# A change to a kernel

A Trainium2 kernel in raw Bass. Each change is traced through the code before it is run; then its result is given, and at the end why.

## The inputs

From the reference program:

~~~python
D_MODEL = 1024
BATCH = 1
SEQ = 1024
DEPTH = 1
RWKV_HEADS = 8
RWKV_HEAD_DIM = 64
RWKV_DIM = RWKV_HEADS * RWKV_HEAD_DIM
DECAY_LORA = 64
ICLR_LORA = 64
GATE_LORA = 128
RWKV_GN_EPS = 64e-5
FOX_HEADS = 8
FOX_HEAD_DIM = 64
FOX_DIM = FOX_HEADS * FOX_HEAD_DIM
Q_BLOCK = 128
SSM_HEADS = 16
SSM_HEAD_DIM = 64
SSM_DIM = SSM_HEADS * SSM_HEAD_DIM
SSM_GROUPS = 2
SSM_STATE = 128
CONV_WIDTH = 4
SSD_CHUNK = 128
SSM_CONV_DIM = SSM_DIM + 2 * SSM_GROUPS * SSM_STATE
NORM_EPS = 1e-5
N_BRANCHES = 3
RWKV_COLS = 3 * RWKV_DIM + DECAY_LORA + ICLR_LORA + GATE_LORA
FOX_COLS = 3 * FOX_DIM + FOX_HEADS
SSM_COLS = SSM_DIM + SSM_CONV_DIM + SSM_HEADS
GATE_COLS = N_BRANCHES * D_MODEL
OFF_FOX = RWKV_COLS
OFF_SSM = OFF_FOX + FOX_COLS
OFF_GATE = OFF_SSM + SSM_COLS
IN_COLS = OFF_GATE + GATE_COLS
N_EXPERTS = 32
N_EXPERT_GROUPS = 4
EXPERTS_PER_GROUP = N_EXPERTS // N_EXPERT_GROUPS
TOP_K = 2
D_EXPERT = 512
DISPATCH_BLOCK = 128
DEEPNORM_ALPHA = (2 * DEPTH) ** 0.25
~~~

The reference program's inputs, by name, type and shape:

~~~text
x: float32 [1, 1024, 1024]
w_in: float32 [1, 1024, 8984]
rwkv_mu: float32 [1, 1792]
rwkv_w0: float32 [1, 512]
rwkv_w_up: float32 [1, 64, 512]
rwkv_a0: float32 [1, 512]
rwkv_a_up: float32 [1, 64, 512]
rwkv_g_up: float32 [1, 128, 512]
rwkv_k_k: float32 [1, 512]
rwkv_k_a: float32 [1, 512]
rwkv_r_k: float32 [1, 512]
rwkv_gn_g: float32 [1, 512]
rwkv_gn_b: float32 [1, 512]
fox_f_bias: float32 [1, 8]
ssm_conv_w: float32 [1, 4, 1536]
ssm_conv_b: float32 [1, 1536]
ssm_dt_bias: float32 [1, 16]
ssm_a_log: float32 [1, 16]
ssm_d: float32 [1, 16]
ssm_norm_g: float32 [1, 1024]
gate_bias: float32 [1, 3, 1024]
w_br_rwkv: float32 [1, 512, 1024]
w_br_fox: float32 [1, 512, 1024]
w_br_ssm: float32 [1, 1024, 1024]
w_out: float32 [1, 1024, 1024]
ln1_g: float32 [1, 1024]
ln1_b: float32 [1, 1024]
router_w: float32 [1024, 32]
router_bias: float32 [32]
exp_w_gate: float32 [1, 32, 1024, 512]
exp_w_up: float32 [1, 32, 1024, 512]
exp_w_down: float32 [1, 32, 512, 1024]
ln2_g: float32 [1, 1024]
ln2_b: float32 [1, 1024]
~~~

## The kernel

This version passes the check below. Parts that the changes do not touch are left out, as marked.

~~~python
from contextlib import ExitStack
import numpy as np
import concourse.bass as bass
from concourse import mybir
F32 = mybir.dt.float32
F32R = mybir.dt.float32r
BF16 = mybir.dt.bfloat16
I32 = mybir.dt.int32
U32 = mybir.dt.uint32
ALU = mybir.AluOpType
ACT = mybir.ActivationFunctionType
AX = mybir.AxisListType
P = 128
# ... lines 14 to 16 left out
NT = T // P
HALF = 512
RH, HD = 8, 64
RT = RH * HD // P
FH = 8
SH, SG, SN = 16, 2, 128
ST = SH * HD // P
# ... lines 24 to 26 left out
DE = 512
FF = DE // P
# ... lines 29 to 40 left out
GATES_IN_SI = [3 * KD - 2, 3 * KD - 1]
GATES_IN_RI, GATES_IN_RC, GATE_IN_FA, GATE_IN_RO = [KD + 5, KD + 6], [KD + 7], KD + 4, KD + 3
# ... lines 43 to 99 left out
    def sb(self, name, shape, dt=F32):
        return self.ctx.enter_context(self.nc.sbuf_tensor(f"{self.stage}_sb_{name}", shape, dt))
# ... lines 102 to 130 left out
def split(eng, high, low, full, rounded, count, done, stood):
# ... lines 132 to 134 left out
    eng.tensor_tensor(low, full, high, ALU.subtract).then_inc(done, 1)
class SplitWeights:
# ... lines 137 to 150 left out
    def cut(self, pool, t, b):
        pool.wait_ge(self.used, t + 1)
        pool.wait_ge(self.loaded, t * 16 + 16)
        split(pool, self.high[b][:, :, :], self.low[b][:, :, :], self.full[:, :, :], self.rounded, t + 1, self.ready,
              self.stood)
# ... lines 156 to 158 left out
class HalvedWeights:
# ... lines 160 to 175 left out
    def cut(self, pool, t, j):
        n = 2 * t + j
        if t >= 2:
            pool.wait_ge(self.used, t - 1)
        pool.wait_ge(self.loaded, n * 16 + 16)
        at = slice(j * self.HK, (j + 1) * self.HK)
        split(pool, self.high[t % 2][:, at, :], self.low[t % 2][:, at, :], self.full[:, :, :], self.rounded, n + 1, self.ready,
              self.stood)
# ... lines 184 to 186 left out
class UnitWeights:
# ... lines 188 to 202 left out
    def cut(self, pool, u, j):
        pool.wait_ge(self.used, u - 1)
        pool.wait_ge(self.loaded, u * 16 + 16)
        split(pool, self.high[j][:, :, :], self.low[j][:, :, :], self.full[:, :, :], self.rounded, u + 1, self.ready, self.stood)
# ... lines 207 to 261 left out
def rwkv_inputs(nc, k):
    with Space(nc, "ri") as s:
# ... lines 264 to 306 left out
        with s.block() as block:
# ... lines 308 to 524 left out
            def _(act):
# ... lines 526 to 544 left out
                def sigmoids(i):
# ... lines 546 to 548 left out
                    nc.scalar.activation(sg, flat(ps_x), ACT.Sigmoid, bias=col(k, "w0", i)).then_inc(sg_ready, 1)
# ... lines 550 to 552 left out
                    nc.scalar.activation(rate, flat(ps_t), ACT.Sigmoid, bias=col(k, "a0", i)).then_inc(rate_ready, 1)
# ... lines 554 to 564 left out
                for i in range(RT):
# ... lines 566 to 578 left out
                    nc.scalar.activation(e_pos, cc, ACT.Exp, scale=-KAPPA).then_inc(exps_ready, 1)
                    act.wait_ge(exps_ready, 4 * i + 1)
                    nc.scalar.activation(e_neg, cc, ACT.Exp, scale=KAPPA).then_inc(exps_ready, 1)
                    nc.scalar.activation(e_ex, cx, ACT.Exp, scale=-KAPPA).then_inc(exps_ready, 1)
                    nc.scalar.activation(k.decays[:, i, :], span[:, :], ACT.Exp, scale=-KAPPA).then_inc(exps_ready, 1)
# ... lines 584 to 588 left out
                    nc.scalar.activation(sq[:, :], sq[:, :], ACT.Exp, scale=-0.5).then_inc(norm_ready, 1)
# ... lines 590 to 623 left out
                def keep_ahead(n, ps, to):
                    act.wait_ge(projected, GATE_AT + n + 1)
                    nc.scalar.activation(to, flat(ps), ACT.Sigmoid, bias=col(k, "gate_bias", ahead[n])).then_inc(ahead_kept, 1)
# ... lines 627 to 710 left out
def rwkv_chunks(nc, k):
    with Space(nc, "rc") as s:
# ... lines 713 to 716 left out
        gate = k.room[:, KD + 1, :]
# ... lines 718 to 727 left out
        ps_p, ps_y = s.ps("p", [P, HALF]), s.ps("y", [P, HALF])
# ... lines 729 to 756 left out
        with s.block() as block:
# ... lines 758 to 789 left out
            def _(pe):
                mm = nc.tensor.matmul
# ... lines 792 to 911 left out
            def _(dve):
# ... lines 913 to 918 left out
                def step(front, back):
# ... lines 920 to 930 left out
                    if back is not None:
                        bc, bb = back[0], back[1]
                        dve.wait_ge(s_done, bc + 1)
                        tt(state[1 - bb][:, :, :], ps_p[:, 0:RT * HD].rearrange("p (t d) -> p t d", d=HD),
                           k.decays[:, :, bass.ds(bc, 1)].to_broadcast([P, RT, HD]), ALU.mult).then_inc(s_scaled, 1)
# ... lines 936 to 945 left out
            def _(act):
                copy = nc.scalar.copy
                def through(back, n):
# ... lines 949 to 953 left out
                    elif n == 1:
                        act.wait_ge(u_done, bc + 1)
                        copy(u[:, :, :].rearrange(flat), ps_y[:, :]).then_inc(u_copied, 1)
# ... lines 957 to 977 left out
                def keep_gate(c):
# ... lines 979 to 982 left out
                    nc.scalar.activation(gate, ps_g[:, :, :].rearrange("p a b -> p (a b)"), ACT.Sigmoid,
                                         bias=col(k, "gate_bias", g)).then_inc(gate_kept, 1)
                    act.wait_ge(gate_kept, c + 1)
                    act.dma_start(k.gates_d[bass.ds(g, 1)].rearrange("o p t -> (o p) t"), gate).then_inc(gate_out, 16)
# ... lines 987 to 1003 left out
def rwkv_merge(nc, k):
    with Space(nc, "ro") as s:
# ... lines 1006 to 1008 left out
        eps = s.sb("eps", [P, 1])
# ... lines 1010 to 1012 left out
        gate = [k.room[:, KD + b, :] for b in range(2)]
# ... lines 1014 to 1030 left out
        with s.block() as block:
            @block.sync
            def _(sp):
# ... lines 1034 to 1041 left out
                def gates(i):
                    if i >= 2:
                        sp.wait_ge(merged, i - 1)
                    sp.dma_start(gate[i % 2], k.gates_d[i]).then_inc(gate_loaded[i % 2], 16)
# ... lines 1046 to 1124 left out
            def _(act):
# ... lines 1126 to 1129 left out
                for i in range(RT):
# ... lines 1131 to 1142 left out
                    nc.scalar.activation(sd[i % 2][:, :], sd[i % 2][:, :], ACT.Exp, scale=-0.5).then_inc(sd_ready, 1)
# ... lines 1144 to 1153 left out
            def _(dve):
                nc.vector.memset(eps[:, :], RWKV_EPS).then_inc(eps_set, 1)
# ... lines 1156 to 1162 left out
                def remain(i):
                    dve.wait_ge(o_rounded, i + 1)
                    nc.vector.tensor_tensor(low_o[:, i, :], k.rwkv_oT[:, i, :], high_o[:, i, :], ALU.subtract).then_inc(o_ready, 1)
# ... lines 1166 to 1182 left out
                for i in range(KD):
# ... lines 1184 to 1187 left out
                    nc.vector.tensor_tensor(k.merged[:, i, :], gate[i % 2], flat(ps_m[i % 2]), ALU.mult).then_inc(merged, 1)
                dve.wait_ge(merged, KD)
DT_AT, SMALL = 32, 48
def fox_project(nc, k):
    with Space(nc, "fp") as s:
# ... lines 1193 to 1201 left out
        bias, a_exp = s.sb("bias", [SMALL, 1]), s.sb("a_exp", [SMALL, 1])
# ... lines 1203 to 1223 left out
        with s.block() as block:
            @block.sync
            def _(sp):
# ... lines 1227 to 1229 left out
                sp.dma_start(bias[fs, :], k.f_bias).then_inc(bias_in, 16)
                sp.dma_start(bias[ds, :], k.dt_bias).then_inc(bias_in, 16)
# ... lines 1232 to 1289 left out
            def _(act):
# ... lines 1291 to 1297 left out
                nc.scalar.activation(ln[:, :], ab[:, :], ACT.Exp).then_inc(log_done, 1)
                act.wait_ge(log_done, 1)
                nc.scalar.activation(ln[:, :], ln[:, :], ACT.Ln, bias=1.0).then_inc(log_done, 1)
                act.wait_ge(bias_in, 48)
                nc.scalar.activation(a_exp[ds, :], a_exp[ds, :], ACT.Exp).then_inc(a_ready, 1)
# ... lines 1303 to 1305 left out
                nc.scalar.activation(ln[ds, :], sums[ds, :], ACT.Exp).then_inc(grown, 1)
# ... lines 1307 to 1312 left out
                nc.scalar.activation(k.dec[:, :, :], k.dec[:, :, :], ACT.Exp).then_inc(dec_ready, 1)
                nc.scalar.activation(k.end[:, :, :], ps_end, ACT.Exp).then_inc(dec_ready, 1)
                act.wait_ge(dec_ready, 2)
            @block.gpsimd
            def _(pool):
# ... lines 1318 to 1320 left out
                for t in range(2, 2 * pairs):
                    w.cut(pool, t, t % 2)
# ... lines 1323 to 1326 left out
                w.cut(pool, 2 * pairs, 0)
                pool.wait_ge(w.ready, 2 * pairs + 2)
            @block.vector
            def _(dve):
# ... lines 1331 to 1333 left out
                v.memset(bias[:, :], 0.0).then_inc(cleared, 1)
                v.memset(a_exp[:, :], 0.0).then_inc(cleared, 1)
                v.tensor_copy(last_row[:, :], mat(k, "ident")[:, P - 1:P].to_broadcast([P, P])).then_inc(row_ready, 1)
                def keep_low(n):
                    dve.wait_ge(copied, n + 1)
                    dve.wait_ge(stored[n % 2], 32 * (n // 2) + 32)
                    v.scalar_tensor_tensor(qk_low[n % 2][:, :], ps[n % 2][:, :, :].rearrange("p a b -> p (a b)"),
                                           HD ** -0.5 if n < pairs else 1.0, qk_high[n % 2][:, :], ALU.mult, ALU.subtract
# ... lines 1342 to 1348 left out
                link(v.tensor_scalar(raw[:, :], ps_s[0:SMALL, :, :].rearrange("p a b -> p (a b)"), bias[:, :], None, ALU.add))
# ... lines 1350 to 1359 left out
                link(v.tensor_tensor(raw[fs, :], raw[fs, :], ln[fs, :], ALU.subtract))
# ... lines 1361 to 1364 left out
                v.tensor_tensor(c_low[:, :], sums[fs, :], c_high[:, :], ALU.subtract).then_inc(c_ready, 1)
# ... lines 1366 to 1369 left out
                for n, t in ((0, k.dt_tok), (1, k.cums_tok)):
                    v.tensor_copy(t[:, :, :], ps_tok[:, :, n * SH:(n + 1) * SH]).then_inc(tok_copied, 1)
                dve.wait_ge(tok_copied, 2)
                dve.wait_ge(end_done, 1)
                v.tensor_tensor(k.dec[:, :, :], ps_end, k.cums_tok[:, :, :], ALU.subtract).then_inc(dec_arg, 1)
                dve.wait_ge(dec_arg, 1)
def fox_attend(nc, k):
    with Space(nc, "fa") as s:
# ... lines 1378 to 1390 left out
        gate = w[:, :, :].rearrange("p a c -> p (a c)")
# ... lines 1392 to 1417 left out
        with s.block() as block:
# ... lines 1419 to 1437 left out
            def _(pe):
# ... lines 1439 to 1441 left out
                mm = nc.tensor.matmul
                pe.wait_ge(consts, 6)
                def score(h, b, n):
# ... lines 1445 to 1448 left out
                    for lo in range(0, end, HALF):
                        hi = min(lo + HALF, end)
                        mm(ps_s[n % 2][:, lo:hi], q_both[b][:, q:q + P], k_high[b][:, lo:hi], start=True, stop=False,
                           skip_group_check=True)
                        mm(ps_s[n % 2][:, lo:hi], q_high[b][:, q:q + P], k_low[b][:, lo:hi], start=False, stop=(hi < end),
                           skip_group_check=True)
                    mm(ps_s[n % 2][:, q:q + P], eye[:, :], far[:, :], start=False, stop=True,
# ... lines 1456 to 1468 left out
                def times_v(h, b, n):
# ... lines 1470 to 1476 left out
                    for j in range(i + 1):
                        for a in range(P // QW):
                            qs = slice(a * QW, (a + 1) * QW)
                            m = mm(ps_o[n % 2][qs, 0:HD], pt[n % 2][:, j, qs], v_now[b][:, j, :],
# ... lines 1481 to 1508 left out
            def _(act):
# ... lines 1510 to 1512 left out
                nc.scalar.activation(gate, ps_t[:, :, :].rearrange("p c t -> p (c t)"), ACT.Sigmoid,
                                     bias=col(k, "gate_bias", GATE_IN_FA)).then_inc(gate_kept, 1)
                act.wait_ge(gate_kept, 1)
                act.dma_start(k.gates_d[GATE_IN_FA], gate).then_inc(gate_out, 16)
# ... lines 1517 to 1521 left out
                def head(h, b):
                    for n in range(NT):
# ... lines 1524 to 1531 left out
                        nc.scalar.activation(p[n % 2][:, 0:end], ps_s[n % 2][:, 0:end], ACT.Exp, bias=neg_max[n % 2][:, :],
# ... lines 1533 to 1559 left out
                nc.vector.tensor_scalar(far[:, :], mat(k, "before"), NEG, None, ALU.mult).then_inc(consts, 1)
# ... lines 1561 to 1604 left out
def ssm_inputs(nc, k):
    with Space(nc, "si") as s:
# ... lines 1607 to 1617 left out
        n_turned = NCONV - SG
# ... lines 1619 to 1624 left out
        with s.block() as block:
# ... lines 1626 to 1659 left out
            def _(act):
# ... lines 1661 to 1668 left out
                def body(t, b, turn):
# ... lines 1670 to 1675 left out
                    if turn and isinstance(t, int):
                        act.wait_ge(turned, t + 3)
                        nc.scalar.copy(k.ssm_tok[:, :, bass.ts(t, P)], ps_t[:, :, :]).then_inc(turn_copied, 1)
# ... lines 1679 to 1683 left out
                nc.scalar.activation(out[0][:, :], ps[0][:, :, :].rearrange("p a b -> p (a b)"), ACT.Sigmoid,
                                     bias=col(k, "gate_bias", GATES_IN_SI[0])).then_inc(gate_kept, 1)
# ... lines 1686 to 1689 left out
            def _(pool):
# ... lines 1691 to 1695 left out
                w.cut(pool, 1, 1)
                with pool.Fori(0, NCONV // 2 - 1) as i:
                    for b in range(2):
                        w.cut(pool, 2 * i + b + 2, b)
                        keep(2 * i + b, b)
                w.cut(pool, NCONV, 0)
                keep(NCONV - 2, 0)
                w.cut(pool, NCONV + 1, 1)
                keep(NCONV - 1, 1)
                w.cut(pool, NCONV + 2, 0)
# ... lines 1706 to 1708 left out
            def _(dve):
# ... lines 1710 to 1725 left out
                def scale(t):
                    dve.wait_ge(turned, t + 3)
                    x = ps_t[:, :, :].rearrange("p c (h d) -> p c h d", d=HD)
                    dt = k.dt_tok[:, :, bass.ts(t, 2)].unsqueeze(3).to_broadcast([P, NT, 2, HD])
                    nc.vector.tensor_tensor(k.ssm_tok[:, :, bass.ts(t, P)].rearrange("p c (h d) -> p c h d", d=HD), x, dt,
# ... lines 1731 to 1741 left out
                for t in range(ST + 1, NCONV):
                    body(t, t % 2, True)
def ssm_mix(nc, k):
    PAIRS, PER = SH // 2, ST // SG
    with Space(nc, "sm") as s:
        lm = [k.mixer_oT[:, b, :].rearrange("p (c t) -> p c t", t=P) for b in range(2)]
        grow = k.mixer_oT[:, 2, :]
# ... lines 1749 to 1764 stand in the diff
        def y(i):
            return k.ssm[:, i, :]
        def flat(p):
            return p[:, :, :].rearrange("p a b -> p (a b)")
        def adds_before(i):
            return i // PER * (PER - 2) + max(0, min(i % PER, PER - 1) - 1)
        with s.block() as block:
            @block.sync
# ... lines 1773 to 1779 stand in the diff
                    if i >= 1:
                        sp.wait_ge(grow_added, i)
                    for n in range(2):
                        sp.dma_start(grow[n * HD:(n + 1) * HD, :], k.ssm_c[1, 2 * i + n:2 * i + n + 1, :].partition_broadcast(HD)
                                     ).then_inc(grow_in, 16)
                w.start(sp)
                rows(0)
                rows(1)
                growth(0)
                w.load(sp, k, 1, 0, T_Z + 1)
                w.load(sp, k, 1, 1, T_Z + 1)
                for i in range(PAIRS):
                    tile = T_Z + i + 2 if i + 2 < PAIRS else T_GATE + 2 * KD
                    if i + 2 <= PAIRS:
                        w.load(sp, k, i + 2, 0, tile)
# ... lines 1795 to 1803 stand in the diff
                for g, ps in ((0, ps_y), (1, ps_f)):
                    for c in range(NT):
                        q = slice(c * P, (c + 1) * P)
                        m = mm(ps[:, c, :], k.ssm[:, ST + g, q], k.ssm[:, ST + SG + g, q], start=True, stop=True)
                    m.then_inc(cb_done, 1)
                def gate(i, half):
                    if i >= 1:
                        pe.wait_ge(silu_done, i)
                    else:
                        pe.wait_ge(ahead_kept, 1)
                    m = w.project(nc, k, ps_z, i, (half,))
                    if half == 1:
                        m.then_inc(z_done, 1)
                def states(i):
                    g = i // PER
                    pe.wait_ge(xd_ready, i + 1)
                    if i >= 1:
                        pe.wait_ge(st_ready, i)
                    if i == PER + 1:
                        pe.wait_ge(root_done, 1)
                    for c in range(NT - 1):
                        m = mm(ps_d[:, c, :], k.ssm_tok[:, c, SH * HD + g * SN:SH * HD + (g + 1) * SN], xd[:, c, :],
                               start=True, stop=True)
                    m.then_inc(d_done, 1)
                def carried(i):
                    g = i // PER
                    pe.wait_ge(st_ready, i + 1)
                    if i == 0:
                        pe.wait_ge(cb_masked, SG)
                    else:
                        pe.wait_ge(carried_grown, i)
# ... lines 1835 to 1850 stand in the diff
                    pe.wait_ge(squared, PER * (g + 1))
                    pe.wait_ge(st_ready, min(PER * (g + 1) + 1, PAIRS))
                    for half in range(2):
                        at = slice(half * HALF, (half + 1) * HALF)
                        out = flat(ps_d)[:, at]
                        mm(out, mat(k, "ones"), acc[:, at], start=True, stop=False)
                        m = mm(out, mat(k, "ones"), zs[:, at], start=False, stop=True)
                    m.then_inc(summed, 1)
                for i in range(PAIRS):
                    gate(i, 0)
# ... lines 1861 to 1879 stand in the diff
                        j = (i - 1) % PER
                        if j == 0:
                            act.wait_ge(squared, i)
                        elif j < PER - 1:
                            act.wait_ge(acc_added, adds_before(i))
                        else:
                            act.wait_ge(summed, i // PER)
                    else:
                        act.wait_ge(ahead_out, 16)
                    nc.scalar.activation(zs[:, :], flat(ps_z), ACT.Silu).then_inc(silu_done, 1)
                def square(i):
                    act.wait_ge(gated, i + 1)
                    if i == PER:
                        act.wait_ge(normed, PER)
                    to = acc if i % PER == 0 else zs
                    nc.scalar.activation(to[:, :], y(i), ACT.Square).then_inc(squared, 1)
                def root(g):
                    act.wait_ge(summed, g + 1)
                    nc.scalar.activation(acc[:, :], flat(ps_d), ACT.Ln, bias=eps[:, :], scale=1.0 / (PER * P)
                                         ).then_inc(root_done, 1)
                    act.wait_ge(root_done, g + 1)
                    nc.scalar.activation(acc[:, :], acc[:, :], ACT.Exp, scale=-0.5).then_inc(inv_done, 1)
                nc.scalar.activation(zs[:, :], flat(ps_z), ACT.Sigmoid, bias=col(k, "gate_bias", GATES_IN_SI[1])
                                     ).then_inc(ahead_kept, 1)
# ... lines 1904 to 1918 stand in the diff
                def mask(h):
                    pool.wait_ge(l_ready, h + 1)
                    pool.wait_ge(cb_masked, SG)
                    tt(lm[h % 2][:, :, :], lm[h % 2][:, :, :], cb[:, h // (SH // SG)], ALU.mult).then_inc(m_ready, 1)
                def add(i):
                    if i % PER in (1, 2):
                        pool.wait_ge(squared, i + 1)
                        if i % PER == 2:
# ... lines 1927 to 1945 stand in the diff
                                    ALU.mult).then_inc(cb_masked, 1)
                def scale_x(i):
                    if i >= 1:
                        dve.wait_ge(d_done, i)
                    for n in range(2):
                        h = 2 * i + n
# ... lines 1952 to 1963 stand in the diff
                        dve.wait_ge(carried_done, i)
                    v.tensor_copy(st[:, 1, :], ps_d[:, 0, :]).then_inc(link_s, 1)
                    for c in range(1, NT - 1):
                        dve.wait_ge(link_s, i * (2 * NT - 5) + 2 * c - 1)
                        for n in range(2):
                            q = slice(n * HD, (n + 1) * HD)
                            m = v.scalar_tensor_tensor(st[:, c + 1, q], st[:, c, q], k.end[:, c, 2 * i + n:2 * i + n + 1],
                                                       ps_d[:, c, q], ALU.mult, ALU.add)
                            if c < NT - 2:
                                m.then_inc(link_s, 1)
                    m.then_inc(st_ready, 1)
                def grown(i):
                    dve.wait_ge(carried_done, i + 1)
# ... lines 1977 to 1983 stand in the diff
                    v.tensor_tensor(y(i)[:, P:T], y(i)[:, P:T], grow[:, P:T], ALU.add).then_inc(grow_added, 1)
                def gate(i):
                    dve.wait_ge(silu_done, i + 1)
                    dve.wait_ge(grow_added, i + 1)
                    v.tensor_tensor(y(i), y(i), zs[:, :], ALU.mult).then_inc(gated, 1)
                def norm(g):
                    dve.wait_ge(inv_done, g + 1)
                    dve.wait_ge(squared, PER * (g + 1))
                    for j in range(PER):
# ... lines 1993 to 2012 stand in the diff
                dve.wait_ge(grow_added, PAIRS)
def merge_branch(nc, k, n, made):
    n_c, at, o = RT, n * RT, k.mixer_oT
    with Space(nc, f"mg{n}") as s:
        w_b = s.sb("w_b", [P, RT, P])
        high_b, low_b = ([s.sb(f"{m}_b{b}", [P, RT, P], F32R) for b in range(2)] for m in ("high", "low"))
        high_o, low_o = ([t[:, c, :] for c in range(RT)] for t in (s.sb("high_o", [P, RT, T], F32R),
                                                                  s.sb("low_o", [P, RT, T], F32R)))
        gate = k.room[:, KD, :]
# ... lines 2022 to 2038 left out
        with s.block() as block:
# ... lines 2040 to 2060 left out
            def _(pool):
                def cut(i, b):
                    if 1 <= i < n_own:
                        w.cut(pool, i, b)
                    pool.wait_ge(b_done, i + 1)
                    pool.wait_ge(b_in, i * 16 + 16)
                    split(pool, high_b[b][:, :, :], low_b[b][:, :, :], w_b[:, :, :], b_rounded, i + 1, b_ready, b_stood)
                tiles(pool, cut)
                pool.wait_ge(g_done, n_own + 2)
                w.cut(pool, n_own, 0)
# ... lines 2071 to 2091 left out
            def _(act):
                act.sem_inc(g_ready, 2)
                def sigmoid(i, b):
# ... lines 2095 to 2098 left out
                    nc.scalar.activation(gate, flat(ps_g[b]), ACT.Sigmoid, bias=col(k, "gate_bias", i + n * KD)
# ... lines 2100 to 2113 left out
            def _(dve):
                dve.sem_inc(termed, 2)
                dve.sem_inc(merged, 2)
                for c in range(n_c):
                    dve.wait_ge(o_rounded, c + 1)
                    nc.vector.tensor_tensor(low_o[c], o[:, c, :], high_o[c], ALU.subtract).then_inc(o_ready, 1)
                dve.wait_ge(before_in, 16)
                def term(i, b):
                    if i < n_own:
                        g = gate
# ... lines 2124 to 2139 left out
def merge_ssm(nc, k):
    gates = [k.mixer_oT[:, c, :] for c in range(RT)] + [k.ssm[:, ST + c, :] for c in range(NCONV - ST)]
    with Space(nc, "mg2") as s:
# ... lines 2143 to 2148 left out
        PER = ST // SG
        last, eps = k.ssm[:, ST - 1, :], s.sb("eps", [P, 1])
# ... lines 2151 to 2154 left out
        with s.block() as block:
# ... lines 2156 to 2166 left out
            def _(pool):
                for t in range(1, n_own + KD):
                    w.cut(pool, t, t % 2)
# ... lines 2170 to 2201 left out
            def _(act):
# ... lines 2203 to 2209 left out
                nc.scalar.activation(k.ssm_acc[:, :], flat(ps[3]), ACT.Ln, bias=eps[:, :], scale=1.0 / (PER * P)
                                     ).then_inc(root_done, 1)
                act.wait_ge(root_done, 1)
                nc.scalar.activation(k.ssm_acc[:, :], k.ssm_acc[:, :], ACT.Exp, scale=-0.5).then_inc(inv_done, 1)
                for i in range(n_own):
                    act.wait_ge(used, i + 3)
                    nc.scalar.activation(gates[i], flat(ps[i % 4]), ACT.Sigmoid, bias=col(k, "gate_bias", 2 * KD + i)
                                         ).then_inc(gate_kept, 1)
                    if i == n_own - 2:
                        act.wait_ge(used, n_own + 2)
                        act.wait_ge(normed, PER)
# ... lines 2221 to 2223 left out
            def _(dve):
                nc.vector.memset(eps[:, :], NORM_EPS).then_inc(eps_set, 1)
# ... lines 2226 to 2228 left out
                for t in range(PER, ST):
                    nc.vector.scalar_tensor_tensor(k.ssm[:, t, :], k.ssm[:, t, :], col(k, "norm_g", t), k.ssm_acc[:, :],
                                                   ALU.mult, ALU.mult).then_inc(normed, 1)
                dve.wait_ge(normed, PER)
                for c in range(ST):
                    dve.wait_ge(o_rounded, c + 1)
                    nc.vector.tensor_tensor(k.x_low[:, c, :], k.ssm[:, c, :], k.x_high[:, c, :], ALU.subtract).then_inc(o_ready, 1)
# ... lines 2236 to 2249 left out
def layer_norm(nc, dve, link, r, out, ln, mv, stats, sd, halves, stood, aggregated, wait_root):
# ... lines 2251 to 2256 left out
    link(v.scalar_tensor_tensor(r[:, :], r[:, :], mv[:, 0:1], ln[:, 0, :], ALU.subtract, ALU.mult))
# ... lines 2258 to 2260 left out
def choose_experts(nc, k, link, bias, grids, rows, lo, hi):
    v, n_t = nc.vector, hi - lo
    tt, ts = v.tensor_tensor, v.tensor_scalar
    idx_of, cand, eq, sel, oh1, oh2 = (t[:, lo:hi, :] for t in (*grids, k.sel, *k.chosen))
    best, first, score, g1 = (t[:, 0:n_t * EG] for t in rows)
    def first_of_max(values, index, n, width, one_hot, value, take_out=None):
        shape = [P, n, width]
        link(v.tensor_reduce(value, values, AX.X, ALU.max))
        link(tt(one_hot, values, value.unsqueeze(2).to_broadcast(shape), ALU.is_lt))
        link(v.scalar_tensor_tensor(one_hot, one_hot, float(P), index, ALU.mult, ALU.add))
        link(v.tensor_reduce(first[:, 0:n], one_hot, AX.X, ALU.min))
        link(tt(one_hot, index, first[:, 0:n].unsqueeze(2).to_broadcast(shape), ALU.is_equal))
# ... lines 2273 to 2276 left out
    link(tt(sel, k.aff[:, lo:hi, :], bias[:, :].unsqueeze(1).to_broadcast([P, n_t, E]), ALU.add))
# ... lines 2278 to 2284 left out
    link(v.tensor_copy(by_group(eq), score.unsqueeze(2).to_broadcast([P, n_t * EG, EPG])))
    link(tt(cand, sel, eq, ALU.mult))
    link(ts(eq, eq, 1.0, -NEG, ALU.subtract, ALU.mult))
# ... lines 2288 to 2290 left out
def out_project(nc, k):
    with Space(nc, "op") as s:
# ... lines 2293 to 2301 left out
        stats, mv, sd, eps = s.sb("stats", [P, 2, 6]), s.sb("mv", [P, 2]), s.sb("sd", [P, 1]), s.sb("eps", [P, 1])
# ... lines 2303 to 2324 left out
        with s.block() as block:
# ... lines 2326 to 2357 left out
            def _(pe):
                mm = nc.tensor.matmul
# ... lines 2360 to 2379 left out
                def logits(t, b):
                    pe.wait_ge(turn_copied, t + 3)
                    pe.wait_ge(logits_copied, t + 1)
                    for c in range(KD):
                        m = mm(ps_l[b][:, 0:E], xt[b][:, c, :], w_r[:, c, :], start=(c == 0), stop=(c == KD - 1))
# ... lines 2385 to 2403 left out
                for n in range(IDLE_PRODUCTS):
                    mm(ps[0][:, n % 2, :], high[1][:, n % KD, :], w_high[:, n % KD, 0:HALF], start=True, stop=True)
# ... lines 2406 to 2408 left out
            def _(act):
# ... lines 2410 to 2417 left out
                def root(t):
                    act.wait_ge(aggregated, t + 1)
                    nc.scalar.activation(sd[:, :], mv[:, 1:2], ACT.Sqrt, bias=eps[:, :]).then_inc(root_done, 1)
# ... lines 2421 to 2428 left out
                root(0)
                root(1)
# ... lines 2431 to 2434 left out
                with act.Fori(1, NT // 2 - 1) as i:
                    for b in range(2):
                        root(2 * i + b)
# ... lines 2438 to 2445 left out
                nc.scalar.activation(warm[:, :], eps[:, :], ACT.Sqrt).then_inc(table_in, 1)
# ... lines 2447 to 2450 left out
                nc.scalar.activation(warm[:, :], eps[:, :], ACT.Sigmoid).then_inc(table_in, 1)
# ... lines 2452 to 2457 left out
            def _(dve):
                v = nc.vector
                v.memset(eps[:, :], LN_EPS).then_inc(eps_set, 1)
# ... lines 2461 to 2469 left out
                for n in range(KD // 2):
                    at = slice(2 * n, 2 * n + 2)
                    dve.wait_ge(w_rounded, n + 1)
                    v.tensor_tensor(w_low[:, at, :], w_parts[n], w_high[:, at, :], ALU.subtract).then_inc(w_ready, 1)
# ... lines 2474 to 2502 left out
def route(nc, k):
    with Space(nc, "rt") as s:
# ... lines 2505 to 2509 left out
        before = s.sb("before", [P, NT + 1, E])
# ... lines 2511 to 2525 left out
        with s.block() as block:
            @block.vector
            def _(dve):
# ... lines 2529 to 2564 left out
                for j in range(2):
# ... lines 2566 to 2568 left out
                    tt(at_place[:, j], iota[:, :].unsqueeze(1).to_broadcast([P, NT, P]),
                       place[:, :, j:j + 1].to_broadcast([P, NT, P]), ALU.is_equal).then_inc(listed, 1)
# ... lines 2571 to 2583 left out
            def _(pe):
                mm = nc.tensor.matmul
                pe.wait_ge(picked, 2)
                mm(ps_count[:, 0:E], mat(k, "ones"), before[:, NT, :], start=True, stop=True).then_inc(counted, 1)
                mm(ps_rank[:, :, :], mat(k, "before"), both[:, :, :], start=True, stop=False)
                mm(ps_rank[:, :, :], mat(k, "ones"), before[:, 0:NT, :], start=False, stop=True).then_inc(ranked, 1)
# ... lines 2590 to 2621 left out
def experts(nc, k):
    with Space(nc, "ex") as s:
        high, low = k.high, [s.sb(f"low{n}", [P, KD * DE], F32R) for n in range(3)]
        xb = k.xb
        gate, h = s.sb("gate", [P, DE]), s.sb("h", [P, DE])
        xt, ht = ([s.sb(f"{n}{i}", [P, c, P], F32R) for i in range(2)] for n, c in (("xt", KD), ("ht", FF)))
        y = [s.sb(f"y{b}", [P, D]) for b in range(2)]
        ps_x, ps_y = s.ps("x", [P, KD, P]), s.ps("y", [P, 2, HALF])
# ... lines 2630 to 2647 left out
        with s.block() as block:
# ... lines 2649 to 2768 left out
            def _(act):
# ... lines 2770 to 2780 left out
                def silu(e):
                    act.wait_ge(used[0], e + 2)
                    act.wait_ge(h_ready, e + 1)
                    nc.scalar.activation(gate[:, :], ps_g[:, :], ACT.Silu).then_inc(silu_done, 1)
# ... lines 2785 to 2788 left out
                def keep_y(e, b):
                    act.wait_ge(used[2], e + 2)
                    act.wait_ge(y_free, e + 1)
                    nc.scalar.copy(y[b][:, :], ps_y[:, :, :].rearrange("p a b -> p (a b)")).then_inc(y_kept, 1)
# ... lines 2793 to 2822 left out
            def _(dve):
# ... lines 2824 to 2830 left out
                def low_w(e, b, part):
                    for half in range(2):
                        dve.wait_ge(high_ready[part], 2 * e + 1 + half)
                        nc.vector.tensor_tensor(part_half(low[part], half), part_half(k.landed[part], half),
                                                part_half(high[part], half), ALU.subtract).then_inc(low_ready[part], 1)
                def times_up(e):
# ... lines 2837 to 2840 left out
                    nc.vector.tensor_tensor(h[:, :], gate[:, :], ps_u[:, :], ALU.mult).then_inc(h_ready, 1)
# ... lines 2842 to 2879 left out
                nc.vector.tensor_tensor(last_ht[1], ps_h[:, :, :], last_ht[0], ALU.subtract).then_inc(last_h_ready, 1)
# ... lines 2881 to 2883 left out
def overflow_experts(nc, k):
    with Space(nc, "ov") as s:
        w_g, w_u, w_d = s.sb("w_g", [P, KD, DE]), s.sb("w_u", [P, KD, DE]), s.sb("w_d", [P, FF, D])
        xb, idx, row, w_idx = k.xb[0], s.sb("idx", [P, 1], U32), s.sb("row", [P, 1], U32), s.sb("w_idx", [P, 1], U32)
        xt, gate, h, ht = s.sb("xt", [P, KD, P]), s.sb("gate", [P, DE]), s.sb("h", [P, DE]), s.sb("ht", [P, FF, P])
        y = s.sb("y", [P, D])
        ps_x, ps_y = s.ps("x", [P, KD, P]), s.ps("y", [P, 2, HALF])
# ... lines 2891 to 2907 left out
        with s.block() as block:
# ... lines 2909 to 2926 left out
            def _(pe):
                mm = nc.tensor.matmul
                def body(j):
# ... lines 2930 to 2947 left out
                    m.then_inc(d_done, 1)
                blocks(pe, body)
            @block.scalar
            def _(act):
                def body(j):
# ... lines 2953 to 2955 left out
                    nc.scalar.activation(gate[:, :], ps_g[:, :], ACT.Silu).then_inc(silu_done, 1)
                blocks(act, body)
            @block.vector
            def _(dve):
                def body(j):
                    dve.wait_ge(silu_done, j + 1)
                    dve.wait_ge(gu_done, 2 * j + 2)
                    nc.vector.tensor_tensor(h[:, :], gate[:, :], ps_u[:, :], ALU.mult).then_inc(h_ready, 1)
                    dve.wait_ge(h_turned, j + 1)
                    nc.vector.tensor_copy(ht[:, :, :], ps_h[:, :, :]).then_inc(h_copied, 1)
                    dve.wait_ge(d_done, j + 1)
                    nc.vector.tensor_copy(y[:, :], ps_y[:, :, :].rearrange("p a b -> p (a b)")).then_inc(y_kept, 1)
                blocks(dve, body)
def combine(nc, k):
    with Space(nc, "cb") as s:
# ... lines 2971 to 2975 left out
        total, less, spread, sd = ([s.sb(f"{n}{b}", [P, 1]) for b in range(2)] for n in ("total", "less", "spread", "sd"))
        eps = s.sb("eps", [P, 1])
# ... lines 2978 to 2984 left out
        with s.block() as block:
# ... lines 2986 to 3035 left out
            def _(dve):
                v = nc.vector
                v.memset(eps[:, :], LN_EPS).then_inc(eps_set, 1)
# ... lines 3039 to 3079 left out
def trunk(nc, aps, stages=None):
    k = Trunk(aps)
    with ExitStack() as ctx:
        def sb(name, shape, dt=F32):
            return ctx.enter_context(nc.sbuf_tensor(name, shape, dt))
# ... lines 3085 to 3093 left out
        room = early.enter_context(nc.sbuf_tensor("room", [P, NCONV - SG, T], F32))
# ... lines 3095 to 3148 left out
def lay_out(inputs):
# ... lines 3150 to 3152 left out
    gate = ssm + 2576
# ... lines 3154 to 3196 left out
~~~

## The check

Each version is built for the chip and then run in the instruction-level simulator with its race detector on. The run must end, and the outputs must be finite and agree with the reference within bounds. A version can fail by a data race, a semaphore race, a deadlock, NaN or inf, wrong values, a read of memory that it has not written, or a refusal by the build. The simulator fills memory that was never written with NaN and refuses most reads of bytes that still belong to an earlier tile.

## Change 1, to the kernel above

~~~diff
--- before.py
+++ after.py
@@ -1749,16 +1749,16 @@
         xd = k.mixer_oT[:, 3, :].rearrange("p (c t) -> p c t", t=P)
         st = s.sb("st", [P, NT, P])
         zs, acc = k.ssm_zs, k.ssm_acc
-        eps = s.sb("eps", [P, 1])
+        eps, started = s.sb("eps", [P, 1]), s.sb("started", [P, NT, SH])
         cb = k.ssm[:, ST:ST + SG, :].rearrange("p g (c t) -> p g c t", t=P)
         ps_z = k.ps_z
         ahead_kept, ahead_out = s.sem("ahead_kept"), s.sem("ahead_out")
         ps_y, ps_f, ps_d = (s.ps(n, [P, NT, P]) for n in ("y", "f", "d"))
         lm_in = [s.sem(f"lm_in{b}") for b in range(2)]
-        (grow_in, cb_done, cb_masked, xd_ready, arg_ready, l_ready, m_ready, d_done, st_ready, carried_done,
+        (grow_in, cb_done, cb_masked, xd_ready, starts_ready, least_ready, l_ready, m_ready, d_done, st_ready, carried_done,
          carried_grown, diag_done, y_taken, grow_added, z_done, silu_done, gated, squared, acc_added, summed, root_done,
          inv_done, normed, eps_set, link_s) = (s.sem(n) for n in (
-             "grow_in", "cb_done", "cb_masked", "xd_ready", "arg_ready", "l_ready", "m_ready", "d_done", "st_ready",
+             "grow_in", "cb_done", "cb_masked", "xd_ready", "starts_ready", "least_ready", "l_ready", "m_ready", "d_done", "st_ready",
              "carried_done", "carried_grown", "diag_done", "y_taken", "grow_added", "z_done", "silu_done", "gated", "squared",
              "acc_added", "summed", "root_done", "inv_done", "normed", "eps_set", "link_s"))
         w = HalvedWeights(s, z_done, k)
@@ -1773,7 +1773,7 @@
             def _(sp):
                 def rows(h):
                     if h >= 2:
-                        sp.wait_ge(diag_done, h - 1)
+                        sp.wait_ge(diag_done, h // 2)
                     sp.dma_start(lm[h % 2][:, :, :].rearrange("p c t -> p (c t)"), k.ssm_c[0, h:h + 1, :].partition_broadcast(P)
                                  ).then_inc(lm_in[h % 2], 16)
                 def growth(i):
@@ -1795,9 +1795,10 @@
                     if i + 1 < PAIRS:
                         rows(2 * i + 2)
                         rows(2 * i + 3)
-                        growth(i + 1)
                     if i + 2 <= PAIRS:
                         w.load(sp, k, i + 2, 1, tile)
+                    if i + 1 < PAIRS:
+                        growth(i + 1)
             @block.tensor
             def _(pe):
                 mm = nc.tensor.matmul
@@ -1835,16 +1836,17 @@
                     for c in range(1, NT):
                         m = mm(ps_f[:, c, :], st[:, c, :], k.ssm[:, ST + SG + g, c * P:(c + 1) * P], start=True, stop=True)
                     m.then_inc(carried_done, 1)
-                def inside(h):
-                    i, b = h // 2, h % 2
-                    pe.wait_ge(m_ready, h + 1)
+                def inside(i):
+                    pe.wait_ge(m_ready, 2 * i + 2)
                     if i == 0:
                         pe.wait_ge(cb_masked, SG)
                     else:
                         pe.wait_ge(y_taken, i)
                     for c in range(NT):
-                        m = mm(ps_y[b * HD:(b + 1) * HD, c, :], k.ssm_tok[:, c, h * HD:(h + 1) * HD], lm[b][:, c, :],
-                               start=True, stop=True)
+                        for b in range(2):
+                            h = 2 * i + b
+                            m = mm(ps_y[b * HD:(b + 1) * HD, c, :], k.ssm_tok[:, c, h * HD:(h + 1) * HD], lm[b][:, c, :],
+                                   start=True, stop=True)
                     m.then_inc(diag_done, 1)
                 def sums(g):
                     pe.wait_ge(acc_added, (PER - 2) * (g + 1))
@@ -1861,19 +1863,21 @@
                     if i == 0:
                         states(0)
                     carried(i)
-                    inside(2 * i)
+                    gate(i, 1)
                     if i == PER:
                         sums(0)
-                    gate(i, 1)
-                    inside(2 * i + 1)
+                    inside(i)
                     if i + 1 < PAIRS:
                         states(i + 1)
             @block.scalar
             def _(act):
                 act.wait_ge(eps_set, 1)
+                act.wait_ge(starts_ready, 1)
                 def spread(h):
-                    act.wait_ge(arg_ready, h + 1)
-                    nc.scalar.activation(lm[h % 2][:, :, :], lm[h % 2][:, :, :], ACT.Exp).then_inc(l_ready, 1)
+                    act.wait_ge(least_ready, h + 1)
+                    for c in range(NT):
+                        m = nc.scalar.activation(lm[h % 2][:, c, :], lm[h % 2][:, c, :], ACT.Exp, bias=started[:, c, h:h + 1])
+                    m.then_inc(l_ready, 1)
                 def silu(i):
                     act.wait_ge(z_done, i + 1)
                     if i >= 1:
@@ -1904,15 +1908,16 @@
                 act.wait_ge(ahead_kept, 1)
                 act.dma_start(k.gates_d[GATES_IN_SI[1]], zs[:, :]).then_inc(ahead_out, 16)
                 spread(0)
+                spread(1)
                 for i in range(PAIRS):
                     if i >= 1:
                         square(i - 1)
-                    spread(2 * i + 1)
+                    silu(i)
+                    if i == PER:
+                        root(0)
                     if i + 1 < PAIRS:
                         spread(2 * i + 2)
-                    if i == PER:
-                        root(0)
-                    silu(i)
+                        spread(2 * i + 3)
             @block.gpsimd
             def _(pool):
                 tt = nc.gpsimd.tensor_tensor
@@ -1927,19 +1932,25 @@
                             pool.wait_ge(acc_added, adds_before(i))
                         tt(acc[:, :], acc[:, :], zs[:, :], ALU.add).then_inc(acc_added, 1)
                 mask(0)
+                w.cut(pool, 1, 0)
+                mask(1)
+                w.cut(pool, 1, 1)
                 for i in range(PAIRS):
-                    for j in range(2):
-                        w.cut(pool, i + 1, j)
                     if i >= 1:
                         add(i - 1)
-                    mask(2 * i + 1)
+                    if i + 2 <= PAIRS:
+                        w.cut(pool, i + 2, 0)
                     if i + 1 < PAIRS:
                         mask(2 * i + 2)
+                        mask(2 * i + 3)
+                    if i + 2 <= PAIRS:
+                        w.cut(pool, i + 2, 1)
                 pool.wait_ge(w.ready, 2 * PAIRS + 2)
             @block.vector
             def _(dve):
                 v = nc.vector
                 v.memset(eps[:, :], NORM_EPS).then_inc(eps_set, 1)
+                v.tensor_scalar(started[:, :, :], k.cums_tok[:, :, :], -1.0, None, ALU.mult).then_inc(starts_ready, 1)
                 for g, ps in ((0, ps_y), (1, ps_f)):
                     dve.wait_ge(cb_done, g + 1)
                     v.tensor_tensor(cb[:, g], ps[:, :, :], mat(k, "before_or_at").unsqueeze(1).to_broadcast([P, NT, P]),
@@ -1952,12 +1963,10 @@
                         m = v.tensor_tensor(xd[:, :, n * HD:(n + 1) * HD], k.ssm_tok[:, :, h * HD:(h + 1) * HD],
                                             k.dec[:, :, h:h + 1].to_broadcast([P, NT, HD]), ALU.mult)
                     m.then_inc(xd_ready, 1)
-                def argument(h):
+                def least(h):
                     dve.wait_ge(lm_in[h % 2], 16 * (h // 2) + 16)
-                    for c in range(NT):
-                        m = v.tensor_scalar(lm[h % 2][:, c, :], lm[h % 2][:, c, :], k.cums_tok[:, c, h:h + 1], 0.0,
-                                            ALU.subtract, ALU.min)
-                    m.then_inc(arg_ready, 1)
+                    v.tensor_tensor(lm[h % 2][:, :, :], lm[h % 2][:, :, :], k.cums_tok[:, :, h:h + 1].to_broadcast([P, NT, P]),
+                                    ALU.min).then_inc(least_ready, 1)
                 def scan(i):
                     dve.wait_ge(d_done, i + 1)
                     if i >= 1:
@@ -1977,7 +1986,7 @@
                     dve.wait_ge(grow_in, 32 * i + 32)
                     v.tensor_tensor(grow[:, P:T], grow[:, P:T], flat(ps_f)[:, P:T], ALU.mult).then_inc(carried_grown, 1)
                 def take(i):
-                    dve.wait_ge(diag_done, 2 * i + 2)
+                    dve.wait_ge(diag_done, i + 1)
                     v.scalar_tensor_tensor(y(i), y(i), col(k, "ssm_d", i), flat(ps_y), ALU.mult, ALU.add).then_inc(y_taken, 1)
                     dve.wait_ge(y_taken, i + 1)
                     dve.wait_ge(carried_grown, i + 1)
@@ -1993,20 +2002,20 @@
                         t = PER * g + j
                         v.scalar_tensor_tensor(y(t), y(t), col(k, "norm_g", t), acc[:, :], ALU.mult, ALU.mult).then_inc(normed, 1)
                 scale_x(0)
-                argument(0)
-                argument(1)
+                least(0)
+                least(1)
                 scan(0)
                 for i in range(PAIRS):
+                    if i + 1 < PAIRS:
+                        scale_x(i + 1)
                     grown(i)
                     if i + 1 < PAIRS:
-                        scale_x(i + 1)
-                        argument(2 * i + 2)
+                        scan(i + 1)
+                        least(2 * i + 2)
+                        least(2 * i + 3)
                     take(i)
                     if i + 1 < PAIRS:
-                        scan(i + 1)
                         gate(i)
-                    if i + 1 < PAIRS:
-                        argument(2 * i + 3)
                     if i == PER:
                         norm(0)
                 dve.wait_ge(normed, PER)
~~~

### Trace

1. Hunks in order.
 - Allocation: new `started` [P, NT, SH] F32 and semaphores `starts_ready`, `least_ready`; `arg_ready` goes.
 - SP: `rows(h)` waits `diag_done >= h // 2`; `growth(i + 1)` moves behind the second weight load.
 - PE: `inside(i)` serves two heads with `b` innermost and one increment; `gate(i, 1)` and `sums(0)` change places, and `inside(i)` comes after both.
 - ACT: `spread` is eight Exps with `bias=started[:, c, h:h+1]`; its calls run a pair ahead; `silu` precedes `root(0)`.
 - Pool: the cuts of `w` and the masks are regrouped.
 - DVE: `started` is made, `argument` becomes `least`, `take` waits `diag_done >= i + 1`, and the loop order changes.

2. Constants: T = 1024, NT = 8, SH = 16, PAIRS = 8, ST = 8, SG = 2, PER = 4. `started` costs 8 * 16 * 4 = 512 bytes per partition. The total cannot be formed from the printed lines. One more semaphore is added to about thirty here, against the 256 on the core, of which some are reserved.

3. Is the arithmetic the same? Before: exp(min(row - tok, 0)). After: min(row, tok), then exp(x + (-tok)). min(row, tok) - tok equals min(row - tok, 0). The Trainium skill's ScalarE page gives `func(scale * in + bias)` as one fused multiply-add, so the subtraction rounds once, and equality gives exactly 0. No positive exponent can arise. `k.cums_tok[:, :, h:h + 1].to_broadcast([P, NT, P])` has the form of the `k.dec` operand in `scale_x`. The bias slice is [P, 1] fp32 in SBUF, which is legal.

4. Who writes `started` before it is read? DVE writes all [P, 8, 16] with `then_inc(starts_ready, 1)`, and ACT holds `act.wait_ge(starts_ready, 1)` before anything uses it. `k.cums_tok` was written and waited for in `fox_project`. Nothing rewrites `started`, so this closes.

5. Can `lm` be overwritten early? Slot h % 2 passes DMA, `least`, `spread`, `mask`, `inside`. For h = 2 and 3, `rows` waits `diag_done >= 1`, set by the last matmul of `inside(0)`, which covers heads 0 and 1. For h = 8 and 9 it waits 4, `inside(3)`. For h = 14 and 15 it waits 7, `inside(6)`. `least(h)` waits `lm_in[h % 2] >= 16 * (h // 2) + 16`: for h = 15, 128, the eighth DMA on that slot. The next DMA of a slot is behind the inside product of the current one, so no two DMAs share the count in flight. `spread` increments only on c = 7; the skill calls ScalarE strict FIFO, and its eight writes are disjoint blocks. `mask` waits `l_ready >= h + 1`, and `inside(i)` waits `m_ready >= 2 * i + 2`.

6. Does alternating heads damage PSUM? Head b writes partitions 64b to 64b + 63 of `ps_y[:, c, :]`. Every product has start and stop true, and nothing accumulates. Clears reach only the quadrants written: 0 and 1, or 2 and 3. Data already written in the bank stays. The two are column tiles of one row span, which may share a bank; matmuls complete in program order. `take(i)` reads after `diag_done >= i + 1`, and `inside(i + 1)` waits `y_taken >= i + 1`. `inside(0)` waits `cb_masked >= 2`, after DVE's reads of the CB products. No collision here.

7. Does the first trip get through? PE: CB products, `gate(0, 0)`, `states(0)` on `xd_ready` 1, `carried(0)` on `st_ready` 1 from `scan(0)`, `gate(0, 1)`, then `inside(0)` on `m_ready` 2. DVE's prologue does `least(0)`, `least(1)`; ACT does `spread(0)`, `spread(1)`; Pool does `mask(0)`, cut, `mask(1)`, cut. None needs loop work from `inside(0)`. DVE trip 0: `scale_x(1)` on `d_done` 1, `grown(0)` on `carried_done` 1 and `grow_in` 32, `scan(1)` on `d_done` 2 from `states(1)` after `inside(0)`. That product needs nothing later on DVE. Then `least(2)`, `least(3)` need DMAs SP issues after `diag_done` 1, before `growth(1)` waits `grow_added` 1. `take(0)` then releases `growth(1)`. The moved growth keeps SP from waiting for `grow_added` ahead of the second weight load.

8. Does Pool or SP close a ring in a middle trip? Trip i = 2: `add(1)` waits `squared` 2, from `square(1)` at the head of ACT's trip 2. `silu(2)` waits `acc_added >= adds_before(2)` = 1, that same add. `w.cut(pool, 4, 0)` waits `used >= 3`, which is `z_done` from `gate(2, 1)`, before `inside(2)`. Masks 6 and 7 follow `spread(6)` and `spread(7)` after `silu(2)`, and rows 6 and 7 follow `inside(2)`. `w.cut(pool, 4, 1)` has its load issued after those rows and before `growth(3)`. `gate(4, 0)` wants that cut only two trips later. The waits inside `load` are left out; load and cut keep the sequence (t, 0), (t, 1).

9. Trip i = 4, the group border. `gate(4, 1)` gives `z_done` 5. `sums(0)` waits `acc_added` 2 (adds 1 and 2), `squared` 4 (`square(3)`, before `silu(4)`) and `st_ready` 5 (`scan(4)` in DVE trip 3). `silu(4)` waits `summed` 1, so `zs` is not overwritten under the sum. `root(0)` then reads `ps_d`. `inside(4)` uses `ps_y`, and `states(5)` waits `root_done` 1 before touching `ps_d`. `scan(5)` waits `d_done` 6 and `norm(0)` waits `inv_done` 1, both later. `square(4)` waits `normed` 4 before writing `acc`. Had `silu` needed `root`, a ring would exist; it does not.

10. Do the swaps on DVE break a reuse? `scale_x(i + 1)` writes `xd` after `d_done >= i + 1`. `scan(i + 1)` writes `st` after `carried_done >= i + 1`; its `link_s` base is 11 per scan, still in scan order. `states(i + 1)` waits `st_ready >= i + 1`, after `ps_d` was read. `grown(i)` precedes `take(i)`, which waits `carried_grown`. `ps_f` is guarded by `carried_grown >= i`.

11. Last trips: cuts run t = 1 in the prologue and 2 to 8 for i = 0 to 6, so `w.ready >= 18` has the same set of cuts as before. Loads match. Masks reach 15, spreads 15, leasts 15. `square(6)` and `add(6)` occur in trip 7, and `gate(7)` stays outside this loop as before.

12. Weighing: no fault was found. The riskiest access is the early reuse of `lm` by `rows(h)`, closed by `sp.wait_ge(diag_done, h // 2)` with the single increment on the last of sixteen ordered matmuls. The remaining doubt is the unprinted waits in `load` and the 512 bytes. The forecast is a pass.

Verdict before the run: it passes the check (chance of passing: 86 in 100).

### Result

The version passed the check. It also gave the right result on a Trainium2 chip.

## Why change 1 passed

A near version produced NaN or inf:

~~~text
NonfiniteError: dt.float32@mixer_oT_set:[[4096, 128], [1, 128]]_acted has 3506 nonfinite elements, 21.39892578125%
~~~

From that version to this one (the hunks that bear on the fault; 5 others are left out):

~~~diff
--- before.py
+++ after.py
@@ -1875,5 +1875,5 @@
                 act.wait_ge(starts_ready, 1)
                 def spread(h):
-                    act.wait_ge(lm_in[h % 2], 16 * (h // 2) + 16)
+                    act.wait_ge(least_ready, h + 1)
                     for c in range(NT):
                         m = nc.scalar.activation(lm[h % 2][:, c, :], lm[h % 2][:, c, :], ACT.Exp, bias=started[:, c, h:h + 1])
@@ -1954,10 +1964,8 @@
                                             k.dec[:, :, h:h + 1].to_broadcast([P, NT, HD]), ALU.mult)
                     m.then_inc(xd_ready, 1)
-                def mask(h):
-                    dve.wait_ge(l_ready, h + 1)
-                    if h == 0:
-                        dve.wait_ge(cb_masked, SG)
-                    v.scalar_tensor_tensor(lm[h % 2][:, :, :], lm[h % 2][:, :, :], 1.0, cb[:, h // (SH // SG)], ALU.min, ALU.mult
-                                           ).then_inc(m_ready, 1)
+                def least(h):
+                    dve.wait_ge(lm_in[h % 2], 16 * (h // 2) + 16)
+                    v.tensor_tensor(lm[h % 2][:, :, :], lm[h % 2][:, :, :], k.cums_tok[:, :, h:h + 1].to_broadcast([P, NT, P]),
+                                    ALU.min).then_inc(least_ready, 1)
                 def scan(i):
                     dve.wait_ge(d_done, i + 1)
~~~

The easiest place to break is the exponent. For pairs that `before_or_at` masks out, `lm - k.cums_tok` can be positive and large. The old `argument` clamped it with `ALU.subtract, ALU.min`. The new code moves the subtraction into `bias=started[:, c, h:h + 1]`, so the clamp must come first. `least(h)` takes `ALU.min` of the row and `k.cums_tok`, and `spread` waits `act.wait_ge(least_ready, h + 1)`. Since min(row, tok) - tok equals min(row - tok, 0), no Exp result exceeds 1.

The near version's `spread` waited only for `lm_in`, so Exp took the raw difference. Its clamp at 1.0 stood after the Exp, in the DVE `mask` (`1.0 ... ALU.min, ALU.mult`). The message names an `_acted` output in `mixer_oT`, where `lm` lies, of 128 by 128 elements: 3506 of 16384 is 21.39892578125%. That is one `[P, P]` block of one Exp, likely overflow to inf. The rule comes from the message: the checker refuses a nonfinite activation output, even where a later min would cap it. No chip run of that version is shown.

The reuse of `lm` holds too: `rows(h)` waits `diag_done >= h // 2`, raised by the last of sixteen matmuls of `inside`.

The trace in hindsight. The forecast was right. Step 3 decided it: its identity and "No positive exponent can arise" are exactly what the near version lacked, though step 12 ranked the `lm` reuse as riskiest instead. The recounts agree: `link_s` 11 per scan, `adds_before(2)` = 1, cuts t = 2 to 8 for trips 0 to 6, and `z_done` 3 for `cut(4, 0)`. Step 8 left the waits inside `load` open and step 2 left the 512 bytes open; the pass settles that the build had room and that the simulated run ended. Step 11's "`gate(7)` stays outside this loop" follows from the printed guard `if i + 1 < PAIRS` before `gate(i)`; only where it is done instead is in lines left out. The correct chip result is separate evidence for that run.

To carry over. When a subtraction is folded into the bias of an Exp, check that the clamp still comes before the Exp; here the checker refused a nonfinite activation output although a later min stood behind it.
